# A change to a kernel

A Trainium2 kernel in raw Bass. Each change is traced through the code before it is run; then its result is given, and at the end why.

## The inputs

From the reference program:

~~~python
D_MODEL = 1024
BATCH = 1
SEQ = 256
DEPTH = 1
GRID_W = 64
CTX_LEN = 256
N_MIXERS = 2
N_A_LAYERS = (DEPTH + N_MIXERS - 1) // N_MIXERS
N_B_LAYERS = DEPTH // N_MIXERS
EPS = 1e-6
HG_EXPAND = 128
HG_HEADS = D_MODEL // HG_EXPAND
HG_DK = HG_EXPAND
HG_DV = D_MODEL // HG_HEADS
HG_F = HG_HEADS * HG_DK
CHUNK = 64
D_RNN = D_MODEL
LRU_BLOCKS = 4
LRU_BW = D_RNN // LRU_BLOCKS
LRU_CONV_W = 4
LRU_C = 8.0
D_FF = 2816
FFN_CONV_W = 3
RET_HEADS = 4
RET_DK = 128
RET_DV = 256
RET_CHUNK = 128
SWA_HEADS = 8
SWA_KV_HEADS = 2
SWA_DH = 64
WINDOW = 128
D_FF_2 = 4 * D_MODEL
RET_QK = RET_HEADS * RET_DK
RET_V = RET_HEADS * RET_DV
SWA_Q = SWA_HEADS * SWA_DH
SWA_KV = SWA_KV_HEADS * SWA_DH
IN_SPLITS = (RET_QK, RET_QK, RET_V, RET_V, SWA_Q, SWA_KV, SWA_KV, D_MODEL, D_MODEL)
D_IN = sum(IN_SPLITS)
SPLIT_IDX = tuple(int(i) for i in np.cumsum(IN_SPLITS)[:-1])
_drawn_inputs = setup_inputs
def setup_inputs(seed=0):
    out = dict(first_inputs(seed))
    for name, value in second_inputs(seed + 1).items():
        if name != "x":
            out[name + "_2"] = value
    return out
def setup_inputs(seed=0):
    import zlib
    import numpy as np
    out = dict(_drawn_inputs(seed))
    spreads = {}
    factors = {'hg_lb_logits': 8.0,
     'hg_gnorm': 2.758,
     'ffn_conv_b': 2.94,
     'sinks_2': 3.299,
     'post_mix_norm_2': 3.718,
     'pre_mlp_norm_2': 12.264,
     'post_mlp_norm_2': 15.99}
    for name, (base, spread) in spreads.items():
        noise = np.random.default_rng([zlib.crc32(name.encode()), seed]).standard_normal(out[name].shape)
        drawn = base * np.exp(spread * noise) if base else spread * noise
        out[name] = __import__('jax').numpy.asarray(drawn.astype(out[name].dtype))
    for name, factor in factors.items():
        out[name] = (out[name] * factor).astype(out[name].dtype)
    return out
~~~

## The kernel

This version passes the check below. Parts that the changes do not touch are left out, as marked.

~~~python
from contextlib import ExitStack
import numpy as np
import concourse.bass as bass
from concourse import mybir
F32 = mybir.dt.float32
F32R = mybir.dt.float32r
I32 = mybir.dt.int32
ACT = mybir.ActivationFunctionType
ALU = mybir.AluOpType
AX = mybir.AxisListType.X
P = 128
D = 1024
KT = D // P
T = 256
TC = 2 * T
EPS = 1e-6
RING = 4
AHEAD = 2
ADA = 6 * KT
# ... lines 20 to 30 left out
JF = D_FF // P
# ... lines 32 to 39 left out
N_FFN = N_HOUT + KT
N_IN2 = N_FFN + 3 * JF
TILES_IN2 = 46
# ... lines 43 to 47 left out
T_QS, T_KS, T_VS, T_QR, T_KR, T_VR, T_GR, T_GS, T_GT = 0, 4, 5, 6, 10, 14, 22, 30, 38
# ... lines 49 to 56 left out
CON = {"ident": 0, "ones": P, "scan": 2 * P, "decay": 2 * P + 2 * TC, "dist": 2 * P + 2 * TC + 3 * P * R_HEADS}
# ... lines 58 to 60 left out
def constants():
# ... lines 62 to 64 left out
    scan = np.ones(TC, np.float32)
# ... lines 66 to 85 left out
IDLE = 10
# ... lines 87 to 89 left out
E_QD, E_QE, E_KE, E_KD = 1, 4, 5, 6
TURN_BANKS = (6, 7, 4, 5)
HOUT_BANKS = (0, 1, 2, 4)
LOW_BANKS = (0, 1, 2, 3)
HIGH_BANKS = (4, 5, 6, 7)
# ... lines 95 to 104 stand in the diff
def ret_at(t, after):
    r, off = divmod(t - RET_FIRST - after, 4)
    return r if off == 0 and 0 <= r < R_HEADS else None
V_FIRST = KT + AHEAD
EARLY = KT + 1 + KT
# ... lines 110 to 119 left out
def v_index(t):
    return 0 if t == T_VS else t - T_VR + 1 if T_VR <= t < T_GR else None
class Chunk:
    def __init__(self, base, m=0, i=0, per=0):
        assert per % RING == 0
        self.n = i * per + (base + m)
        self.slot = (base + m) % RING
        self.round = i * (per // RING) + (base + m) // RING
        self.least = base + m
def build(nc, tok_in, cc_in, ada_in, stream_in, par_in, con_in, msk_in, sink_in, post_mix_in, post_mlp_in, out):
    ctx = ExitStack()
    with ctx:
# ... lines 132 to 134 left out
        def S(name):
            if name not in sems:
                sems[name] = ctx.enter_context(nc.semaphore(name))
            return sems[name]
# ... lines 139 to 146 left out
        xres = sb("xres", KT * T)
        tok = sb("tok", KT * TC)
        wide = sb("wide", KT * TC)
        h_hi = sb("h_hi", KT * TC, F32R)
        h_lo = sb("h_lo", KT * TC, F32R)
# ... lines 152 to 156 left out
        psum = [ctx.enter_context(nc.psum_tensor(f"bank{i}", [P, 512], F32)) for i in range(8)]
        ident = con[:, 0:P]
        ones = con[:, P:2 * P]
# ... lines 160 to 174 left out
        eps = tiny(1)
# ... lines 176 to 179 left out
        mod = tiny(ADA)
# ... lines 181 to 184 left out
        eps_sq = tiny(1)
        final_sq = tiny(KT)
        final_pre = tiny(KT)
# ... lines 188 to 201 left out
        rstd = part(TC)
# ... lines 203 to 252 left out
        v_tmp = [part(T) for _ in range(2)]
        silu_g = tok[:, 0:KT * T]
        gate_s = tok[:, KT * T:2 * KT * T]
        def in2_dst(t):
            for first, n, dst in ((T_QS, 4, s_q), (T_KS, 1, s_k), (T_QR, 4, r_q), (T_KR, 4, r_k)):
                if first <= t < first + n:
                    return dst[:, (t - first) * T:(t - first + 1) * T]
            return None
        def gate_dst(t):
            dst, k = (silu_g, t - T_GR) if t < T_GS else (gate_s, t - T_GS) if t < T_GT else (gate_r, t - T_GT)
            return dst[:, k * T:(k + 1) * T]
# ... lines 264 to 300 left out
        def hi(act, c):
            if c.least >= N_ALL:
                return
            n = c.least
            if staged(n) is not None:
                act.wait_ge(S(f"ada_in{staged(n) // 2}"), 16)
            elif n < EARLY:
                act.wait_ge(S(f"loaded{c.slot}"), 16 if n < RING else 32)
            else:
                act.wait_ge(S(f"loaded{c.slot}"), c.round * 16 + (16 - 16 * SKIPPED[c.slot]))
            if n >= RING:
                act.wait_ge(S("multiplied"), c.n - (RING - 1))
            act.activation(w_hi[c.slot][:, :], source(c), ACT.Copy).then_inc(S("split_hi"), 1)
        def source(c):
            return raw[c.slot][:, :] if staged(c.least) is None else ada_raw[staged(c.least)]
        def lo(dve, c):
            if c.least >= N_ALL:
                return
            dve.wait_ge(S("split_hi"), c.n + 1)
            dve.tensor_tensor(w_lo[c.slot][:, :], source(c), w_hi[c.slot][:, :].bitcast(F32),
                              ALU.subtract).then_inc(S("split_lo"), 1)
# ... lines 322 to 326 left out
        def column_tile(pe, c, dst, width, n_tok, halfway=None):
            pe.wait_ge(S("split_lo"), c.n + 1)
            for k in range(KT):
                last = three(pe, dst, c.slot, slice(k * P, k * P + P), h_hi[:, k * width:k * width + n_tok],
                             h_lo[:, k * width:k * width + n_tok], k == 0, k == KT - 1)
                if halfway is not None and k == KT // 2 - 1:
                    halfway()
            last.then_inc(S("multiplied"), 1)
        def first_columns_late(pe, chunks, dsts, input_tiles):
            for c in chunks:
                pe.wait_ge(S("split_lo"), c.n + 1)
            for k in range(KT):
                pe.wait_ge(S("h_hi"), input_tiles + k + 1)
                for c, dst in zip(chunks, dsts):
                    for w in (w_hi, w_lo):
                        pe.matmul(dst, w[c.slot][:, k * P:k * P + P], h_hi[:, k * T:k * T + T], start=k == 0 and w is w_hi,
                                  stop=False, skip_group_check=True)
            for k in range(KT):
                pe.wait_ge(S("h_lo"), input_tiles + k + 1)
                for c, dst in zip(chunks, dsts):
                    last = pe.matmul(dst, w_hi[c.slot][:, k * P:k * P + P], h_lo[:, k * T:k * T + T], start=False,
                                     stop=k == KT - 1, skip_group_check=True)
                    if k == KT - 1:
                        last.then_inc(S("multiplied"), 1)
        def first_columns(pe, chunks, dsts, input_tiles):
            for c in chunks:
                pe.wait_ge(S("split_lo"), c.n + 1)
            for k in range(KT):
                pe.wait_ge(S("h_lo"), input_tiles + k + 1)
                x = slice(k * T, k * T + T)
                for c, dst in zip(chunks, dsts):
                    last = three(pe, dst, c.slot, slice(k * P, k * P + P), h_hi[:, x], h_lo[:, x], k == 0, k == KT - 1)
                    if k == KT - 1:
                        last.then_inc(S("multiplied"), 1)
        def row_tile(pe, c, banks, a_hi, a_lo, first, stop, halfway=None):
            pe.wait_ge(S("split_lo"), c.n + 1)
            for m in range(KT):
                last = three(pe, psum[banks[m // 2]][:, (m % 2) * T:(m % 2) * T + T], c.slot,
                             slice(m * P, m * P + P), a_hi, a_lo, first and m % 2 == 0, stop)
                if stop and m in (1, 3, 5):
                    last.then_inc(S("bank_done"), 1)
                if halfway is not None and m == KT // 2 - 1:
                    halfway()
            last.then_inc(S("multiplied"), 1)
        def row_tokens(pe, chunks, banks, acts, first, stop):
            for c in chunks:
                pe.wait_ge(S("split_lo"), c.n + 1)
            for n in range(4):
                x, w = slice((n // 2) * P, (n // 2) * P + P), slice((n % 2) * 512, (n % 2) * 512 + 512)
                for c, (a_hi, a_lo) in zip(chunks, acts):
                    start, end = first and c is chunks[0], stop and c is chunks[-1]
# ... lines 378 to 381 left out
                    if n == 3:
                        last.then_inc(S("multiplied"), 1)
                if stop and n < 3:
                    last.then_inc(S("bank_done"), 1)
        def wait_bank(engine, product, n_done, b):
            if b < 3:
                engine.wait_ge(S("bank_done"), 3 * product + b + 1)
            else:
                engine.wait_ge(S("multiplied"), n_done)
# ... lines 391 to 398 left out
        def norm_sum(pe, k, bank=7):
            for m in range(KT):
                pe.wait_ge(S("norm_squares"), squares_before(k) + m + 1)
                last = pe.matmul(psum[bank][:, 0:T], ones, wide[:, m * T:m * T + T], start=m == 0, stop=m == KT - 1)
            last.then_inc(S("norm_summed"), 1)
# ... lines 404 to 411 stand in the diff
        def wait_residual(engine, update, m):
            engine.wait_ge(S("residual"), update * KT + m + 1)
        def square_residual(act, update):
            for m in range(KT):
                wait_residual(act, update, m)
                act.activation(wide[:, m * T:m * T + T], xres[:, m * T:m * T + T], ACT.Square).then_inc(S("norm_squares"), 1)
        normed = wide[:, KT * T:2 * KT * T]
        final_rstd = rstd[:, T:2 * T]
        weighted = normed[:, (KT - 1) * T:KT * T]
        def add_weighted_squares(dve, m):
            square = wide[:, m * T:m * T + T]
            dve.wait_ge(S("norm_squares"), KT + m + 1)
            if m == 0:
                dve.wait_ge(S("final_weights"), 2)
                dve.tensor_scalar(weighted, square, final_sq[:, 0:1], None, ALU.mult).then_inc(S("weighted"), 1)
            else:
                dve.wait_ge(S("weighted"), m)
                dve.scalar_tensor_tensor(weighted, square, final_sq[:, m:m + 1], weighted, ALU.mult,
                                         ALU.add).then_inc(S("weighted"), 1)
# ... lines 431 to 450 stand in the diff
                    dve.scalar_tensor_tensor(normed[:, m * T:m * T + T], xres[:, m * T:m * T + T], gain(m), rstd[:, 0:T],
                                             ALU.mult, ALU.mult).then_inc(S("h_full"), 1)
                if m >= behind:
                    t = m - behind
# ... lines 455 to 464 stand in the diff
                    wait_bank(dve, product, n_done, m // 2)
                x = xres[:, m * T:m * T + T]
                dve.scalar_tensor_tensor(x, psum[banks[m // 2]][:, (m % 2) * T:(m % 2) * T + T], gain(m), x,
                                         ALU.mult, ALU.add).then_inc(S("residual"), 1)
                if behind is not None and m >= 2:
                    behind(m - 2)
# ... lines 471 to 476 left out
        def square_tokens(act, i, product, n_done, banks, weight):
            for n in range(4):
                wait_bank(act, product, n_done, n)
                act.activation(by_half(wide, n), psum[banks[n]][:, :], ACT.Square,
                               accum_out=post_sum[i][:, n:n + 1]).then_inc(S("post_squares"), 1)
                if n % 2 == 1:
# ... lines 483 to 486 left out
                    act.activation(r, post_sum[i][:, n:n + 1], ACT.Ln, scale=weight(tile),
                                   bias=post_base[i][:, tile:tile + 1]).then_inc(S("post_rstd"), 1)
                    act.wait_ge(S("post_rstd"), 4 * i + 2 * tile + 1)
                    act.activation(r, r, ACT.Exp, scale=-0.5).then_inc(S("post_rstd"), 1)
        def add_post(dve, i, row, banks, base, factor):
            def scale(n):
# ... lines 493 to 495 left out
            def add(n):
                dve.wait_ge(S("post_scaled"), 4 * i + n + 1)
                dve.scalar_tensor_tensor(by_half(x_tok, n), by_half(normed, n), post_r[i][:, n // 2:n // 2 + 1],
                                         by_half(x_tok, n), ALU.mult, ALU.add).then_inc(S("x_new"), 1)
# ... lines 500 to 503 left out
            scale(0)
            scale(1)
            dve.wait_ge(S("post_rstd"), 4 * i + 2)
            add(0)
            start_sum(1)
            scale(2)
# ... lines 510 to 581 left out
        def _(act):
# ... lines 583 to 586 left out
            act.activation(cs_parts[:, :, 0:2], cs_pairs, ACT.Copy).then_inc(S("cs_hi"), 1)
            log_exp_tables(act)
            def copy_rows(q):
                act.wait_ge(S("multiplied"), ada_number(4 * q + 3) + 1)
                act.activation(mod_rows[q][0:4, :], psum[4 + q][0:4, :], ACT.Copy).then_inc(S("mod_rows"), 1)
            def modulate(k):
                act.wait_ge(S("mod_first"), k // 4 + 1)
                act.wait_ge(S("tok_normed"), k + 1)
                for at, gain, shift in ((k * TC, gain_l, mod), (k * TC + T, gain_c, mod_c)):
                    x = tok[:, at:at + T]
                    act.activation(x, x, ACT.Identity, scale=gain[:, k:k + 1], bias=shift[:, k:k + 1]).then_inc(S("modulated"), 1)
# ... lines 598 to 605 left out
            act.wait_ge(S("eps"), 1)
            act.activation(rstd, psum[1][:, :], ACT.Ln, scale=1.0 / D, bias=eps).then_inc(S("tok_rstd"), 1)
            act.wait_ge(S("tok_rstd"), 1)
            act.activation(rstd, rstd, ACT.Exp, scale=-0.5).then_inc(S("tok_rstd"), 1)
# ... lines 610 to 634 left out
            def move_even(first):
                for i in (first, first + 2):
                    act.wait_ge(S("v_bank"), i // 4 * 3 + i % 4 + 1)
                    move_values(lambda dst, src: act.activation(dst, src, ACT.Copy), i).then_inc(S("v_even"), 1)
# ... lines 639 to 647 left out
            def silu_parts(h, n_done):
                act.wait_ge(S("multiplied"), n_done)
                act.activation(qg_s, psum[2][:, :], ACT.Sigmoid).then_inc(S("qg_sigmoid"), 1)
# ... lines 651 to 653 left out
            def exps(h, old):
# ... lines 655 to 659 left out
                for d in range(2):
                    total = d * TC + (TC - 1 if d == 0 else T)
                    act.activation(e_kd[:, d * TC + T:(d + 1) * TC], b_buf[:, d * TC + T:(d + 1) * TC], ACT.Exp,
                                   scale=-1.0, bias=b_buf[:, total:total + 1]).then_inc(S("exps"), 1)
                act.wait_ge(S("distances"), h * 4 + 2)
                act.activation(e_qe, d1, ACT.Exp).then_inc(S("exps"), 1)
                act.activation(e_ke, d1, ACT.Exp, scale=-1.0).then_inc(S("exps"), 1)
# ... lines 667 to 672 left out
            def out_rstd(h, total):
                act.wait_ge(S("o_summed"), h + 1)
                act.activation(o_rs, total, ACT.Ln, scale=1.0 / P, bias=eps).then_inc(S("o_rstd"), 1)
                act.wait_ge(S("o_rstd"), h * 2 + 1)
                act.activation(o_rs, o_rs, ACT.Exp, scale=-0.5).then_inc(S("o_rstd"), 1)
            def out_hi(h):
                act.wait_ge(S("y_full"), h + 1)
                act.activation(y_hi[:, bass.ds(h * T, T)], y_f, ACT.Copy).then_inc(S("y_hi"), 1)
            def copy_turned(n_done, src, dst):
                act.wait_ge(S("k_turned"), n_done)
                act.activation(dst, src, ACT.Copy).then_inc(S("k_dT"), 1)
            def head(h, at, prev, prev2):
# ... lines 685 to 697 left out
                for d in range(2):
                    act.wait_ge(S("multiplied"), at(d).n + 1)
                    act.activation(f_buf[:, d * TC:(d + 1) * TC], psum[d][:, :], ACT.Sigmoid).then_inc(S("f_sigmoid"), 1)
# ... lines 701 to 709 left out
                act.activation(k_buf, f_buf, ACT.Copy, scale=-1.0, bias=1.0).then_inc(S("k"), 1)
# ... lines 711 to 727 left out
            act.dma_start(by_tile(xres[:, :]), by_tile(tok_in)[:, :, 0:T]).then_inc(S("xres_in"), 16)
# ... lines 729 to 731 left out
            hi(act, Chunk(N_HOUT, 7))
            out_squares(HEADS - 1)
            out_rstd(HEADS - 1, last_sum)
            hi(act, Chunk(N_FFN))
# ... lines 736 to 742 stand in the diff
                if has_old:
                    act.wait_ge(S("u_full"), t - 1)
                for half in range(2):
                    act.activation(conv[p][half], psum[4 + 2 * half + p][:, 0:T], ACT.Identity,
                                   scale=p1("conv_w", t + (2 * JF + half * JF)),
                                   bias=p1("conv_b", t + half * JF)).then_inc(S("conv_mid"), 1)
# ... lines 749 to 751 left out
                act.activation(y_hi[:, s * T:s * T + T], u_f[p], ACT.Copy).then_inc(S("u_hi"), 1)
# ... lines 753 to 764 left out
                    t = FFN_PEEL + u - 1
                    ffn_tile(i * 4 + t, t % 2, t % 4, i * 12 + (ffn_first(t) + 2), True)
                    hi(act, Chunk(ffn_first(FFN_PEEL), 3 * u + 2 + AHEAD, i, 12))
            ffn_tile(JF - 1, (JF - 1) % 2, (JF - 1) % 4, ffn_first(JF - 1) + 2, True)
# ... lines 769 to 793 stand in the diff
                if e >= 2:
                    act.wait_ge(S("p_turned"), e - 1)
                act.activation(s_p[p][:, 0:P], s_b[p][:, 0:P], ACT.Exp, scale=S_DH ** -0.5, bias=s_neg[p][:, 0:1],
                               accum_out=s_sum[p][:, 0:1]).then_inc(S("s_exp"), 1)
                act.activation(s_p[p][:, P:3 * P], s_b[p][:, P:3 * P], ACT.Exp, scale=S_DH ** -0.5,
                               bias=s_neg[p][:, 1:2], accum_out=s_sum[p][:, 1:2]).then_inc(S("s_exp"), 1)
                act.activation(s_sink[p], s_neg[p], ACT.Exp, bias=sink[:, e:e + 1]).then_inc(S("s_exp"), 1)
            def probs_copy(e):
# ... lines 802 to 804 left out
                act.activation(s_pT[e % 2], psum[7][:, 0:3 * P], ACT.Copy).then_inc(S("p_T"), 1)
# ... lines 806 to 810 left out
            def ret_rstd():
# ... lines 812 to 814 left out
                act.activation(r_rs, r_rs, ACT.Exp, scale=-0.5).then_inc(S("r_rstd"), 1)
            def ret_hi(r):
                act.wait_ge(S("r_full"), r + 1)
                x = slice(2 * r * T, 2 * (r + 1) * T)
# ... lines 819 to 833 stand in the diff
                if swa_at(t, 6) == S_HEADS - 1:
                    act.wait_ge(S("swa"), S_HEADS)
                    act.activation(h_hi[:, 8 * T:12 * T], swa, ACT.Copy).then_inc(S("swa_hi"), 1)
                    act.dma_start(post_mix, post_mix_in.partition_broadcast(P)).then_inc(S("post_mix_in"), 16)
                if X_FIRST < t <= X_FIRST + 8 and (t - X_FIRST) % 2 == 1:
                    n = (t - X_FIRST) // 2
                    act.wait_ge(S("x_turned"), n + 1)
                    act.activation(by_half(x_tok, n), psum[V_BANK][:, :], ACT.Copy).then_inc(S("x_copied"), 1)
# ... lines 842 to 844 left out
                if r is not None:
# ... lines 846 to 854 left out
            for m in range(KT):
                act.wait_ge(S("mg_full"), m + 1)
                act.activation(h_hi[:, m * T:m * T + T], gate_r[:, m * T:m * T + T], ACT.Copy).then_inc(S("mg_hi"), 1)
# ... lines 858 to 862 left out
            for m in range(KT):
                act.wait_ge(S("x_back"), 3 + m // 4)
                act.activation(h_hi[:, m * T:m * T + T], psum[m // 2][:, (m % 2) * T:(m % 2) * T + T], ACT.Copy,
                               scale=p1("pre_mlp", m)).then_inc(S("h_hi"), 1)
            def square_x():
                for n in range(4):
                    act.activation(by_half(wide, n), by_half(x_tok, n), ACT.Square,
                                   accum_out=x_sum[:, n:n + 1]).then_inc(S("post_squares"), 1)
            def mlp_tile(t, p, s, n_done, has_old):
                act.wait_ge(S("multiplied"), n_done)
# ... lines 873 to 876 left out
                act.activation(y_hi[:, s * T:s * T + T], u_f[p], ACT.Copy).then_inc(S("m_hi"), 1)
# ... lines 878 to 898 left out
        def _(pe):
            pe.wait_ge(S("eps"), 1)
# ... lines 901 to 906 left out
            def ada(i):
# ... lines 908 to 915 left out
                last.then_inc(S("multiplied"), 1)
# ... lines 917 to 922 left out
            def values(j, halfway=None):
                c, half = Chunk(value_number(j)), j // 4
                pe.wait_ge(S("split_lo"), c.n + 1)
                for b in range(2):
                    k = 2 * (j % 4) + b
                    pe.wait_ge(S("h_lo"), 2 * k + 2)
# ... lines 929 to 938 left out
                last.then_inc(S("multiplied"), 1)
            for i in range(KT):
                ada(i)
                warm(TOPPED[i])
                if i == 3:
                    pe.wait_ge(S("tok_added"), KT - 1)
                    pe.matmul(psum[1][:, :], ones, wide[:, 0:TC], start=True, stop=True).then_inc(S("tok_summed"), 1)
# ... lines 946 to 1090 left out
            norm_sum(pe, 0)
            keep_clock(pe, HOUT_BANKS[0], IDLE)
            def ffn_up(j, p, c, has_old, first=False):
                if first:
                    first_columns(pe, c, [psum[4][:, 0:T], psum[6][:, 0:T]], 2 * KT)
# ... lines 1096 to 1098 left out
                column_tile(pe, c[0], psum[4 + p][:, 0:T], T, T)
                column_tile(pe, c[1], psum[6 + p][:, 0:T], T, T)
            def ffn_down(t, s, c, first, last):
                pe.wait_ge(S("u_lo"), t + 1)
                row_tile(pe, c, LOW_BANKS, y_hi[:, s * T:s * T + T], y_lo[:, s * T:s * T + T], first, last)
# ... lines 1104 to 1108 left out
            with pe.Fori(0, (JF - FFN_PEEL) // 4) as i:
                for u in range(4):
                    j = FFN_PEEL + u
                    c = [Chunk(ffn_first(FFN_PEEL), 3 * u + m, i, 12) for m in range(3)]
                    ffn_up(i * 4 + j, j % 2, c, True)
# ... lines 1114 to 1127 stand in the diff
            def swa_scores(e):
                g, x = e // 4, (e % 4) * T
                rows = slice(S_DH * g, S_DH * g + S_DH)
                if e == 0:
                    pe.wait_ge(S("in2_copied"), T_VS)
# ... lines 1133 to 1145 left out
            def swa_values(e):
                g, q = e // 4, S_DH * (e % 2)
                pe.wait_ge(S("p_T"), e + 1)
                if e == 0:
                    pe.wait_ge(S("v2"), 1)
# ... lines 1151 to 1156 left out
            def turn_x(n):
                pe.wait_ge(S("residual"), 3 * KT)
                pe.wait_ge(S("v2"), 9)
                if n >= 1:
                    pe.wait_ge(S("x_copied"), n)
                for j in range(4):
                    at = (4 * (n % 2) + j) * T + (n // 2) * P
                    last = pe.transpose(psum[V_BANK][:, j * P:j * P + P], xres[:, at:at + P], ident)
# ... lines 1165 to 1190 left out
            def ret_sum(r):
                pe.wait_ge(S("r_added"), r + 1)
                if r == 0:
                    pe.wait_ge(S("p_T"), S_HEADS)
                else:
# ... lines 1196 to 1212 stand in the diff
                    turn_x((t - X_FIRST) // 2)
                for after, step in ((0, swa_scores), (3, turn_probs), (4, swa_values)):
                    if swa_at(t, after) is not None:
                        step(swa_at(t, after))
                for after, step in ((0, ret_scores), (2, ret_values), (4, ret_sum)):
                    if ret_at(t, after) is not None:
# ... lines 1219 to 1222 left out
            for k in range(4):
                x = slice((8 + k) * T, (9 + k) * T)
                row_tile(pe, Chunk(N_SOUT, k), HIGH_BANKS, h_hi[:, x], h_lo[:, x], k == 0, k == 3)
            pe.wait_ge(S("gate"), TILES_IN2 - T_GS)
            pe.wait_ge(S("x_copied"), 4)
            for k in range(KT):
                x = slice(k * T, (k + 1) * T)
                pe.wait_ge(S("r_lo"), k // 2 + 1)
                row_tile(pe, Chunk(N_ROUT, k), LOW_BANKS, y_hi[:, x], y_lo[:, x], k == 0, k == KT - 1)
            def merged(k):
                return h_hi[:, k * T:(k + 1) * T], h_lo[:, k * T:(k + 1) * T]
# ... lines 1234 to 1238 left out
            for n in range(4):
# ... lines 1240 to 1245 left out
                if n == 1:
                    keep_clock(pe, HIGH_BANKS[0], IDLE // 2)
            def mlp_up(j, p, c, has_old):
                if has_old:
                    pe.wait_ge(S("m_relu"), j - 1)
                column_tile(pe, c, psum[4 + p][:, 0:T], T, T)
            def mlp_down(t, s, c, first, last):
                pe.wait_ge(S("m_lo"), t + 1)
                row_tokens(pe, [c], LOW_BANKS, [grown(s)], first, last)
# ... lines 1255 to 1269 left out
        def _(dve):
# ... lines 1271 to 1285 left out
            dve.memset(eps, EPS).then_inc(S("eps"), 1)
            dve.wait_ge(S("cs_hi"), 2)
            dve.tensor_tensor(cs_parts[:, :, 2:4], cs_pairs, cs_parts[:, :, 0:2].bitcast(F32),
                              ALU.subtract).then_inc(S("cs_lo"), 1)
            def quarter(q):
# ... lines 1291 to 1294 left out
                for w, dst in ((0, mod), (1, mod_c)):
                    dve.tensor_tensor(dst[:, x], turned[:, :, w], p1("b_ada", at, 4), ALU.add).then_inc(S("quarter_part"), 1)
# ... lines 1297 to 1307 left out
            def norm_tokens(k):
# ... lines 1309 to 1311 left out
                dve.tensor_tensor(x, x, rstd, ALU.mult).then_inc(S("tok_normed"), 1)
            def split_tokens(k):
                x = slice(k * TC, (k + 1) * TC)
                dve.wait_ge(S("modulated"), 2 * k + 2)
                dve.tensor_copy(h_hi[:, x], tok[:, x]).then_inc(S("h_hi"), 2)
                dve.wait_ge(S("h_hi"), 2 * k + 2)
                dve.tensor_tensor(h_lo[:, x], tok[:, x], h_hi[:, x].bitcast(F32), ALU.subtract).then_inc(S("h_lo"), 2)
            def add_token_squares(n):
                dve.wait_ge(S("tok_squares"), n + 1)
                for k in (2 * n, 2 * n + 1):
                    if k >= 2:
                        dve.wait_ge(S("tok_added"), k - 1)
                    if k >= 1:
                        dve.tensor_tensor(wide[:, 0:TC], wide[:, 0:TC], wide[:, k * TC:(k + 1) * TC], ALU.add).then_inc(S("tok_added"), 1)
# ... lines 1326 to 1332 left out
            dve.tensor_tensor(lb_d[:, 16:32], p1("lb1", 0, 16), lb_m, ALU.subtract).then_inc(S("lb_diff"), 1)
# ... lines 1334 to 1445 left out
            def out_lo(h):
                dve.wait_ge(S("y_hi"), h + 1)
                dve.tensor_tensor(y_lo[:, bass.ds(h * T, T)], y_f, y_hi[:, bass.ds(h * T, T)].bitcast(F32),
                                  ALU.subtract).then_inc(S("y_lo"), 1)
            def forget(h):
                for d in range(2):
                    dve.wait_ge(S("f_sigmoid"), h * 2 + (d + 1))
                    x = f_buf[:, d * TC:(d + 1) * TC]
                    dve.tensor_scalar(x, x, lb_om[:, bass.ds(h + d * HEADS, 1)], lb[:, bass.ds(h + d * HEADS, 1)],
                                      ALU.mult, ALU.add).then_inc(S("f"), 1)
# ... lines 1456 to 1463 left out
            def states(h):
# ... lines 1465 to 1467 left out
                for d in range(2):
                    dve.wait_ge(S("state"), h * 4 + (d + 1))
                    dve.scalar_tensor_tensor(state[:, (2 * d + 1) * P:(2 * d + 2) * P], state[:, 2 * d * P:(2 * d + 1) * P],
                                             e_pair[:, d:d + 1], kv_at(d, 1), ALU.mult, ALU.add).then_inc(S("state"), 1)
            def scan(h):
                dve.wait_ge(S("log_f"), h + 1)
                dve.tensor_tensor_scan(b_buf[:, 0:TC], scan_mask[0], f_buf[:, 0:TC], 0.0, ALU.mult, ALU.add).then_inc(S("scanned"), 1)
                dve.tensor_tensor_scan(b_buf[:, TC:2 * TC][:, ::-1], scan_mask[1], f_buf[:, TC:2 * TC][:, ::-1], 0.0,
                                       ALU.mult, ALU.add).then_inc(S("scanned"), 1)
# ... lines 1477 to 1506 left out
            dve.tensor_tensor(mod[:, late], psum[7][:, 0:GROUPS * KT], p1("b_ada", ADA_FIRST, GROUPS * KT),
                              ALU.add).then_inc(S("mod_late"), 1)
# ... lines 1509 to 1522 left out
            dve.tensor_tensor(mod[:, 4 * KT:ADA], psum[6][:, 0:LATE * KT], p1("b_ada", 4 * KT, LATE * KT),
                              ALU.add).then_inc(S("mod_all"), 1)
# ... lines 1525 to 1529 left out
            dve.tensor_scalar(final_sq, final_sq, EPS, None, ALU.add).then_inc(S("final_weights"), 1)
# ... lines 1531 to 1540 left out
            add_product(dve, lambda m: mod[:, 2 * KT + m:2 * KT + m + 1], 0, N_FFN, HOUT_BANKS)
            dve.wait_ge(S("norm_rstd"), 2 * 1)
            norm_input(dve, 1, lambda m: gain_2[:, m:m + 1], lambda m: mod[:, 3 * KT + m:3 * KT + m + 1])
            def ffn_tile(t, p, s):
                for half in range(2):
# ... lines 1546 to 1548 left out
                    dve.scalar_tensor_tensor(x[:, 1:T], z[:, 0:T - 1], p1("conv_w", t + half * JF), x[:, 1:T],
                                             ALU.mult, ALU.add).then_inc(S("conv_left"), 1)
                for half in range(2):
# ... lines 1552 to 1554 left out
                    dve.scalar_tensor_tensor(x[:, 0:T - 1], z[:, 1:T], p1("conv_w", t + (4 * JF + half * JF)), x[:, 0:T - 1],
                                             ALU.mult, ALU.add).then_inc(S("conv"), 1)
# ... lines 1557 to 1560 left out
                dve.tensor_tensor(y_lo[:, s * T:s * T + T], u_f[p], y_hi[:, s * T:s * T + T].bitcast(F32),
                                  ALU.subtract).then_inc(S("u_lo"), 1)
# ... lines 1563 to 1572 left out
                    lo(dve, Chunk(ffn_first(FFN_PEEL), 3 * u + AHEAD, i, 12))
                    lo(dve, Chunk(ffn_first(FFN_PEEL), 3 * u + 1 + AHEAD, i, 12))
                    t = FFN_PEEL + u - 1
                    ffn_tile(i * 4 + t, t % 2, t % 4)
                    lo(dve, Chunk(ffn_first(FFN_PEEL), 3 * u + 2 + AHEAD, i, 12))
# ... lines 1578 to 1589 stand in the diff
                z = psum[V_BANK][:, 0:T]
                if v == 0:
                    dve.tensor_copy(s_v, z).then_inc(S("v2"), 1)
                else:
                    x = (v - 1) * P
                    dve.tensor_copy(split2(r_v)[:, :, x:x + P], split2(z)).then_inc(S("v2"), 1)
            def centre_values():
                x = r_v.rearrange("p (n e) -> p n e", e=R_DV)
                dve.wait_ge(S("v2"), 9)
                dve.tensor_reduce(v_mean, x, AX, ALU.add).then_inc(S("v_step"), 1)
                dve.wait_ge(S("v_step"), 1)
                dve.tensor_scalar(v_mean, v_mean, 1.0 / R_DV, None, ALU.mult).then_inc(S("v_step"), 1)
                dve.wait_ge(S("v_step"), 2)
# ... lines 1603 to 1611 stand in the diff
                dve.wait_ge(S("s_scores"), e + 1)
                if e >= 2:
                    dve.wait_ge(S("s_exp"), 3 * (e - 1))
                dve.scalar_tensor_tensor(s_b[p], dist, -slope * S_DH ** 0.5, psum[5 + p][:, 0:3 * P], ALU.mult,
                                         ALU.add).then_inc(S("s_biased"), 1)
# ... lines 1617 to 1622 left out
            def softmax_norm(e):
                p = e % 2
                dve.wait_ge(S("s_exp"), 3 * e + 3)
                dve.tensor_tensor(s_den[p], s_sum[p], s_sink[p], ALU.add).then_inc(S("s_den"), 1)
# ... lines 1627 to 1629 left out
                for x, b in ((slice(0, P), 0), (slice(P, 3 * P), 1)):
# ... lines 1631 to 1641 left out
            def ret_gate(r):
                dve.wait_ge(S("r_squares"), r + 1)
                x = slice(2 * r * T, 2 * (r + 1) * T)
                dve.wait_ge(S("g_silu"), 2 * r + 2)
                dve.tensor_tensor(r_t[:, x], psum[4][:, :], silu_g[:, x], ALU.mult).then_inc(S("r_gated"), 1)
            def ret_add(r):
                dve.wait_ge(S("r_squares"), r + 1)
                dve.tensor_tensor(r_sq[:, 0:T], r_sq[:, 0:T], r_sq[:, T:2 * T], ALU.add).then_inc(S("r_added"), 1)
            def ret_mean(r):
                dve.wait_ge(S("r_summed"), r + 1)
                dve.tensor_scalar(r_rs[:, r * T:r * T + T], psum[7][:, 0:T], 1.0 / R_DV, EPS, ALU.mult,
                                  ALU.add).then_inc(S("r_mean"), 1)
# ... lines 1654 to 1657 left out
                dve.tensor_tensor(x, x, over_tiles(r_rs[:, r * T:r * T + T], 2), ALU.mult).then_inc(S("r_full"), 1)
            def ret_lo(r):
                x = slice(2 * r * T, 2 * (r + 1) * T)
                dve.wait_ge(S("r_hi"), r + 1)
                dve.tensor_tensor(y_lo[:, x], r_t[:, x], y_hi[:, x].bitcast(F32), ALU.subtract).then_inc(S("r_lo"), 1)
# ... lines 1663 to 1678 stand in the diff
                if swa_at(t, 7) == S_HEADS - 1:
                    dve.wait_ge(S("swa_hi"), 1)
                    dve.tensor_tensor(h_lo[:, 8 * T:12 * T], swa, h_hi[:, 8 * T:12 * T].bitcast(F32),
                                      ALU.subtract).then_inc(S("swa_lo"), 1)
                for after, step in ((1, ret_decay), (4, ret_add), (4, ret_gate), (5, ret_mean)):
                    if ret_at(t, after) is not None:
# ... lines 1685 to 1687 left out
            for n in range(N_SOUT, N_MOUT):
# ... lines 1689 to 1695 left out
                if n == N_ROUT:
                    dve.wait_ge(S("gate"), KT)
# ... lines 1698 to 1703 left out
            dve.wait_ge(S("gate"), 2 * KT)
            for m in range(KT + 2):
# ... lines 1706 to 1710 left out
                if 1 <= m <= KT:
                    x = gate_r[:, (m - 1) * T:m * T]
                    dve.wait_ge(S("ret_gated"), m)
                    dve.tensor_tensor(x, x, gate_s[:, (m - 1) * T:m * T], ALU.add).then_inc(S("mg_full"), 1)
                if m >= 2:
                    x = slice((m - 2) * T, (m - 1) * T)
                    dve.wait_ge(S("mg_hi"), m - 1)
                    dve.tensor_tensor(h_lo[:, x], gate_r[:, x], h_hi[:, x].bitcast(F32), ALU.subtract).then_inc(S("mg_lo"), 1)
# ... lines 1719 to 1728 left out
            for m in range(KT):
                dve.wait_ge(S("h_hi"), 4 * KT + m + 2 - m % 2)
                x = slice(m * T, m * T + T)
                dve.scalar_tensor_tensor(h_lo[:, x], psum[m // 2][:, (m % 2) * T:(m % 2) * T + T], p1("pre_mlp", m),
                                         h_hi[:, x].bitcast(F32), ALU.mult, ALU.subtract).then_inc(S("h_lo"), 1)
            def mean_square_x():
                dve.wait_ge(S("post_squares"), 8)
                dve.tensor_tensor(x_rsq, x_sum[:, 0:4:2], x_sum[:, 1:4:2], ALU.add).then_inc(S("post_step"), 1)
                dve.wait_ge(S("post_step"), 3)
                dve.tensor_scalar(x_rsq, x_rsq, 1.0 / D, EPS, ALU.mult, ALU.add).then_inc(S("post_step"), 1)
# ... lines 1739 to 1744 left out
            def mlp_tile(t, p, s):
# ... lines 1746 to 1748 left out
                dve.tensor_tensor(y_lo[:, s * T:s * T + T], u_f[p], y_hi[:, s * T:s * T + T].bitcast(F32),
                                  ALU.subtract).then_inc(S("m_lo"), 1)
# ... lines 1751 to 1833 left out
~~~

## The check

Each version is built for the chip and then run in the instruction-level simulator with its race detector on. The run must end, and the outputs must be finite and agree with the reference within bounds. A version can fail by a data race, a semaphore race, a deadlock, NaN or inf, wrong values, a read of memory that it has not written, or a refusal by the build. The simulator fills memory that was never written with NaN and refuses most reads of bytes that still belong to an earlier tile. The race detector takes semaphore waits and drains, with what follows from them, as order. Queue order serves between TensorE's matmuls and transposes, except in the row-tile case below; on another engine it does not order a compute instruction's write after an earlier compute instruction's read, whatever the distance. It also counts as data races, when nothing orders them, two engines on one PSUM bank and 32-partition quadrant, reads included; two matmuls from different row tiles of one tiling mode into one bank and quadrant; and two Pool instructions in which different Q7 cores both read or both write the same 16 partitions, the cores being counted from each operand's start partition. A wait on an engine's compute instruction covers its earlier compute instructions. Most reads of SBUF or PSUM bytes last written under another tensor's name are refused, padding included.

## Change 1, to the kernel above

~~~diff
--- before.py
+++ after.py
@@ -95,10 +95,17 @@
 FFN_PEEL = 6
 MLP_PEEL = 4
 X_FIRST = T_GR + 6
+PLAIN_FIRST = 5
+RESIDUAL_FIRST = PLAIN_FIRST + KT + 2
 SWA_FIRST = T_QR
 RET_FIRST = SWA_FIRST + 2 * S_HEADS + 2
-IN2_BANKS = 3
 V_BANK = 3
+def in2_bank(t):
+    return (0, 1, 2, 4, 5)[t] if t < 5 else (t + 1) % 3
+def bank_before(t):
+    return None if t < 5 else t - 5 if t < 8 else t - 3
+def copied_at(t):
+    return () if t < 3 else (0, 1) if t == 3 else (2, 3) if t == 4 else (t - 1,)
 def swa_at(t, after):
     e, odd = divmod(t - SWA_FIRST - after, 2)
     return e if odd == 0 and 0 <= e < S_HEADS else None
@@ -404,8 +411,8 @@
         def keep_clock(pe, bank, n):
             for _ in range(n):
                 pe.matmul(psum[bank][:, 0:P], ones, ones, start=True, stop=True, skip_group_check=True)
-        def norm_rstd(act, k, bank=7, dst=rstd[:, 0:T], eps=eps):
-            act.wait_ge(S("norm_summed"), k + 1)
+        def norm_rstd(act, k, summed, bank=7, dst=rstd[:, 0:T], eps=eps):
+            act.wait_ge(S("norm_summed"), summed)
             act.activation(dst, psum[bank][:, 0:T], ACT.Ln, scale=1.0 / D, bias=eps).then_inc(S("norm_rstd"), 1)
             act.wait_ge(S("norm_rstd"), 2 * k + 1)
             act.activation(dst, dst, ACT.Exp, scale=-0.5).then_inc(S("norm_rstd"), 1)
@@ -431,20 +438,35 @@
         def weighted_sum(pe):
             pe.wait_ge(S("weighted"), KT)
             pe.matmul(psum[6][:, 0:T], ones, weighted, start=True, stop=True).then_inc(S("norm_summed"), 1)
+        def add_plain_squares(dve, m):
+            dve.wait_ge(S("norm_squares"), KT + m + 1)
+            if m >= 2:
+                dve.wait_ge(S("plain"), m - 1)
+            dve.tensor_tensor(wide[:, 0:T], wide[:, 0:T], wide[:, m * T:m * T + T], ALU.add).then_inc(S("plain"), 1)
+        def plain_sum(pe):
+            pe.wait_ge(S("plain"), KT - 1)
+            pe.wait_ge(S("v2"), 1)
+            pe.matmul(psum[V_BANK][:, 0:T], ones, wide[:, 0:T], start=True, stop=True).then_inc(S("norm_summed"), 1)
         def scale_residual(dve, m):
             x = xres[:, m * T:m * T + T]
             if m == 0:
-                dve.wait_ge(S("norm_rstd"), 2 * 2)
+                dve.wait_ge(S("norm_rstd"), 2 * 3)
             dve.scalar_tensor_tensor(x, x, p1("final", m), final_rstd, ALU.mult, ALU.mult).then_inc(S("residual"), 1)
-        def split_h_hi(act, q, shift=None):
+        def split_h_hi(act, q, shift):
             for m in range(KT):
                 act.wait_ge(S("h_full"), (q - 1) * KT + m + 1)
                 x, dst = normed[:, m * T:m * T + T], h_hi[:, m * T:m * T + T]
-                if shift is None:
-                    act.activation(dst, x, ACT.Copy).then_inc(S("h_hi"), 1)
-                else:
-                    act.activation(dst, x, ACT.Identity, bias=shift(m)).then_inc(S("h_hi"), 1)
-        def norm_input(dve, q, gain, shift=None):
+                act.activation(dst, x, ACT.Identity, bias=shift(m)).then_inc(S("h_hi"), 1)
+        def scaled_hi(act, update, m):
+            x = slice(m * T, m * T + T)
+            wait_residual(act, update, m)
+            act.activation(h_hi[:, x], xres[:, x], ACT.Copy, scale=final_pre[:, m:m + 1]).then_inc(S("h_hi"), 1)
+        def scaled_lo(dve, q, m):
+            x = slice(m * T, m * T + T)
+            dve.wait_ge(S("h_hi"), (q + 1) * KT + m + 1)
+            dve.scalar_tensor_tensor(h_lo[:, x], xres[:, x], final_pre[:, m:m + 1], h_hi[:, x].bitcast(F32), ALU.mult,
+                                     ALU.subtract).then_inc(S("h_lo"), 1)
+        def norm_input(dve, q, gain, shift):
             behind = 2
             for m in range(KT + behind):
                 if m < KT:
@@ -455,10 +477,7 @@
                     x, dst = normed[:, t * T:t * T + T], h_lo[:, t * T:t * T + T]
                     high = h_hi[:, t * T:t * T + T].bitcast(F32)
                     dve.wait_ge(S("h_hi"), (q + 1) * KT + t + 1)
-                    if shift is None:
-                        dve.tensor_tensor(dst, x, high, ALU.subtract).then_inc(S("h_lo"), 1)
-                    else:
-                        dve.scalar_tensor_tensor(dst, x, shift(t), high, ALU.add, ALU.subtract).then_inc(S("h_lo"), 1)
+                    dve.scalar_tensor_tensor(dst, x, shift(t), high, ALU.add, ALU.subtract).then_inc(S("h_lo"), 1)
         def add_product(dve, gain, product, n_done, banks, behind=None):
             for m in range(KT):
                 if m % 2 == 0:
@@ -736,7 +755,7 @@
             out_hi(HEADS - 1)
             hi(act, Chunk(N_FFN, 1))
             square_residual(act, 0)
-            norm_rstd(act, 0)
+            norm_rstd(act, 0, 1)
             split_h_hi(act, 1, lambda m: mod[:, 3 * KT + m:3 * KT + m + 1])
             def ffn_tile(t, p, s, n_done, has_old):
                 act.wait_ge(S("multiplied"), n_done)
@@ -769,25 +788,22 @@
             hi(act, Chunk(N_IN2 - 2, AHEAD))
             hi(act, Chunk(N_IN2 - 1, AHEAD))
             log_exp_tables(act)
+            hi(act, Chunk(N_IN2, AHEAD))
+            for m in range(KT):
+                scaled_hi(act, 1, m)
             square_residual(act, 1)
-            norm_rstd(act, 1, dst=final_rstd)
-            norm_rstd(act, 2, bank=6, eps=eps_sq)
-            split_h_hi(act, 2)
-            def evacuate(t):
-                act.wait_ge(S("multiplied"), N_IN2 + t + 1)
-                z = psum[t % IN2_BANKS][:, 0:T]
-                dst = in2_dst(t)
-                if dst is not None:
-                    act.activation(dst, z, ACT.Copy).then_inc(S("in2_copied"), 1)
-                elif t < T_GR:
-                    v = v_index(t)
-                    if v >= 2:
-                        act.wait_ge(S("v2_turned"), v - 1)
-                    act.activation(v_tmp[v % 2], z, ACT.Copy).then_inc(S("in2_copied"), 1)
-                elif t < T_GS:
-                    act.activation(gate_dst(t), z, ACT.Sigmoid).then_inc(S("g_sigmoid"), 1)
+            hi(act, Chunk(N_IN2, 1 + AHEAD))
+            def gate_sigmoid(t):
+                act.wait_ge(S("in2_copied"), t + 1)
+                if t < T_GS:
+                    g = t - T_GR
+                    if g < 2:
+                        act.wait_ge(S("v2_turned"), 9)
+                    else:
+                        act.wait_ge(S("g_silu"), g - 1)
+                    act.activation(v_tmp[g % 2], gate_dst(t), ACT.Sigmoid).then_inc(S("g_sigmoid"), 1)
                 else:
-                    act.activation(gate_dst(t), z, ACT.Sigmoid).then_inc(S("gate"), 1)
+                    act.activation(gate_dst(t), gate_dst(t), ACT.Sigmoid).then_inc(S("gate"), 1)
             def softmax_exp(e):
                 p = e % 2
                 act.wait_ge(S("s_neg"), e + 1)
@@ -819,15 +835,19 @@
                 act.activation(y_hi[:, x], r_t[:, x], ACT.Copy).then_inc(S("r_hi"), 1)
             act.wait_ge(S("small_in"), 32)
             for t in range(TILES_IN2 + 1):
-                if t < TILES_IN2:
+                if 2 <= t < TILES_IN2:
                     hi(act, Chunk(N_IN2, t + AHEAD))
+                if t == 3:
+                    norm_rstd(act, 1, 2, bank=6, eps=eps_sq)
+                if t == PLAIN_FIRST + KT + 1:
+                    norm_rstd(act, 2, 3, bank=V_BANK, dst=final_rstd)
                 e = swa_at(t, 2)
                 if e is not None:
                     softmax_exp(e)
                 if t == T_GR + 1:
                     act.preload_act_table_set("sigmoid_and_others")
-                if t >= 1:
-                    evacuate(t - 1)
+                if t - 1 >= T_GR:
+                    gate_sigmoid(t - 1)
                 e = swa_at(t, 4)
                 if e is not None:
                     probs_copy(e)
@@ -1114,14 +1134,13 @@
                     ffn_down(i * 4 + (j - 2), (j - 2) % 4, c[2], False, False)
             for t in range(JF - 2, JF):
                 ffn_down(t, t % 4, Chunk(N_IN2 - JF + t), False, t == JF - 1)
-            norm_sum(pe, 1)
-            weighted_sum(pe)
-            keep_clock(pe, LOW_BANKS[0], IDLE)
             def turn_values(t):
                 v = v_index(t)
                 pe.wait_ge(S("in2_copied"), t + 1)
                 if v >= 1:
                     pe.wait_ge(S("v2"), v)
+                if v == 1:
+                    pe.wait_ge(S("norm_rstd"), 2 * 2 + 1)
                 for b in range(2):
                     last = pe.transpose(psum[V_BANK][:, b * P:b * P + P], v_tmp[v % 2][:, b * P:b * P + P], ident)
                 last.then_inc(S("v2_turned"), 1)
@@ -1196,17 +1215,17 @@
                     pe.wait_ge(S("r_mean"), r)
                 pe.matmul(psum[7][:, 0:T], ones, r_sq[:, 0:T], start=True, stop=True).then_inc(S("r_summed"), 1)
             for t in range(TILES_IN2):
-                old = t - IN2_BANKS
-                if 0 <= old < T_GR:
-                    pe.wait_ge(S("in2_copied"), old + 1)
-                elif T_GR <= old < T_GS:
-                    pe.wait_ge(S("g_silu"), old - T_GR + 1)
-                elif old >= T_GS:
-                    pe.wait_ge(S("gate"), old - T_GS + 1)
+                if bank_before(t) is not None:
+                    pe.wait_ge(S("in2_copied"), bank_before(t) + 1)
                 if t == 0:
-                    first_columns(pe, [Chunk(N_IN2), Chunk(N_IN2, 1)], [psum[0][:, 0:T], psum[1][:, 0:T]], 3 * KT)
+                    pe.wait_ge(S("residual"), KT + 4)
+                    first_columns_late(pe, [Chunk(N_IN2), Chunk(N_IN2, 1)], [psum[in2_bank(i)][:, 0:T] for i in range(2)], 3 * KT)
                 elif t >= 2:
-                    column_tile(pe, Chunk(N_IN2, t), psum[t % IN2_BANKS][:, 0:T], T, T)
+                    column_tile(pe, Chunk(N_IN2, t), psum[in2_bank(t)][:, 0:T], T, T)
+                if t == 3:
+                    weighted_sum(pe)
+                if t == PLAIN_FIRST + KT:
+                    plain_sum(pe)
                 if t >= 1 and v_index(t - 1) is not None:
                     turn_values(t - 1)
                 if X_FIRST <= t < X_FIRST + 8 and (t - X_FIRST) % 2 == 0:
@@ -1578,12 +1597,25 @@
             ffn_tile(JF - 1, (JF - 1) % 2, (JF - 1) % 4)
             lo(dve, Chunk(N_IN2 - 2, AHEAD))
             lo(dve, Chunk(N_IN2 - 1, AHEAD))
-            add_product(dve, lambda m: mod[:, 5 * KT + m:5 * KT + m + 1], 1, N_IN2, LOW_BANKS,
-                        lambda m: add_weighted_squares(dve, m))
-            add_weighted_squares(dve, KT - 2)
-            add_weighted_squares(dve, KT - 1)
-            dve.wait_ge(S("norm_rstd"), 2 * 3)
-            norm_input(dve, 2, lambda m: final_pre[:, m:m + 1])
+            add_product(dve, lambda m: mod[:, 5 * KT + m:5 * KT + m + 1], 1, N_IN2, LOW_BANKS)
+            for m in range(KT):
+                scaled_lo(dve, 2, m)
+            lo(dve, Chunk(N_IN2, AHEAD))
+            lo(dve, Chunk(N_IN2, 1 + AHEAD))
+            for m in range(KT):
+                add_weighted_squares(dve, m)
+            def evacuate(t):
+                if t == 0:
+                    dve.wait_ge(S("norm_rstd"), 2 * 2)
+                dve.wait_ge(S("multiplied"), N_IN2 + t + 1)
+                v = v_index(t)
+                if v is not None:
+                    dst = v_tmp[v % 2]
+                    if v >= 2:
+                        dve.wait_ge(S("v2_turned"), v - 1)
+                else:
+                    dst = in2_dst(t) if t < T_GR else gate_dst(t)
+                dve.tensor_tensor(dst, psum[in2_bank(t)][:, 0:T], rstd[:, 0:T], ALU.mult).then_inc(S("in2_copied"), 1)
             def values2(t):
                 v = v_index(t)
                 dve.wait_ge(S("v2_turned"), v + 1)
@@ -1603,9 +1635,9 @@
                 dve.tensor_tensor(x, x, v_mean.rearrange("p (n o) -> p n o", o=1).broadcast_to([P, 8, R_DV]),
                                   ALU.subtract).then_inc(S("v_step"), 1)
             def silu(t):
-                x = gate_dst(t)
-                dve.wait_ge(S("g_sigmoid"), t - T_GR + 1)
-                dve.tensor_tensor(x, psum[t % IN2_BANKS][:, 0:T], x, ALU.mult).then_inc(S("g_silu"), 1)
+                g, x = t - T_GR, gate_dst(t)
+                dve.wait_ge(S("g_sigmoid"), g + 1)
+                dve.tensor_tensor(x, v_tmp[g % 2], x, ALU.mult).then_inc(S("g_silu"), 1)
             def softmax_max(e):
                 p = e % 2
                 slope = 2.0 ** (-8.0 / S_HEADS * (e + 1))
@@ -1663,16 +1695,20 @@
             dve.tensor_scalar(sink_neg, sink[:, :], -1.0, None, ALU.mult).then_inc(S("sink_neg"), 1)
             dve.wait_ge(S("sink_neg"), 1)
             for t in range(TILES_IN2 + 1):
-                if t < TILES_IN2:
+                if 2 <= t < TILES_IN2:
                     lo(dve, Chunk(N_IN2, t + AHEAD))
-                if t < KT:
-                    scale_residual(dve, t)
+                for old in copied_at(t):
+                    evacuate(old)
+                if PLAIN_FIRST <= t < PLAIN_FIRST + KT - 1:
+                    add_plain_squares(dve, t - PLAIN_FIRST + 1)
+                if RESIDUAL_FIRST <= t < RESIDUAL_FIRST + KT:
+                    scale_residual(dve, t - RESIDUAL_FIRST)
                 if t >= 2 and v_index(t - 2) is not None:
                     values2(t - 2)
                 if t == T_GR + 2:
                     centre_values()
-                if T_GR <= t - 1 < T_GS:
-                    silu(t - 1)
+                if T_GR <= t - 2 < T_GS:
+                    silu(t - 2)
                 for after, step in ((1, softmax_max), (2, softmax_norm), (5, swa_copy)):
                     if swa_at(t, after) is not None:
                         step(swa_at(t, after))
~~~

### Trace

1. Hunks in order.
- Constants: `in2_bank`, `bank_before`, `copied_at`, `PLAIN_FIRST` = 5, `RESIDUAL_FIRST` = 15; `IN2_BANKS` goes.
- `norm_rstd` takes an explicit `norm_summed` count.
- New `add_plain_squares`/`plain_sum` (wide[:, 0:T], V_BANK = 3, semaphore `plain`); `scale_residual` waits 2*3.
- `scaled_hi`/`scaled_lo` fill h_hi/h_lo straight from xres with final_pre; the `shift is None` arms go.
- ACT: early hi/square order, `gate_sigmoid` through v_tmp, two `norm_rstd` calls inside the loop.
- PE: sums moved into the loop, `first_columns_late`, new bank waits.
- DVE: `evacuate` multiplies by rstd[:, 0:T]; silu one trip later.

2. Algebra. The old path multiplied x·final·pre by the per-token factor in `norm_input`, before the matmul. The new one multiplies W·(x·final·pre) by one per-token factor afterwards. That factor comes from bank 6, whose weights include `final_sq, final_sq, EPS, None, ALU.add`, with eps_sq. With 1/rf² = mean x² + eps, the factor is 1/sqrt(mean(f²x²) + eps·mean x² + eps²), which is right if eps_sq is eps squared (its write is left out). The old input had no shift, so the scale commutes with the matmul. Tokens run along the free dimension of both bank and rstd, so the elementwise multiply matches.

3. Norm counts. norm 0 leaves norm_summed 1 and norm_rstd 2. `weighted_sum` makes 2; `norm_rstd(act, 1, 2, bank=6, eps=eps_sq)` waits 2, then norm_rstd 3, 4, into rstd[:, 0:T]. `plain_sum` makes 3; k = 2 waits 3, then 5, 6, into final_rstd. `evacuate(0)` waits 4 and `scale_residual` waits 6. Both fit.

4. split_tokens gives 16 and split_h_hi 1 gives 24. `scaled_lo` waits 24+m+1; `first_columns_late(..., 3 * KT)` waits 24+k+1 on h_hi, then on h_lo. Are old h_hi readers finished when scaled_hi writes? It waits residual 8+m+1, whose DVE instruction waits bank_done of the final row tile, or `multiplied`. That is after all ffn_up matmuls, and the Trainium skill's TensorE page says matmuls complete in program order. Closed, and scaled_lo inherits it through h_hi.

5. Banks on entry. Tiles 0 and 1 write banks 0 and 1 after residual KT+4 = 12: update 1, m = 0..3, exactly the readers of those banks. Tile 2 (bank 2) comes after all eight h_hi waits, hence after residual 16. Tiles 3 and 4 take banks 4 and 5, last read in the FFN by ACT and DVE. Tile 3 waits split_lo for N_IN2+3; `lo(dve, Chunk(N_IN2, 1 + AHEAD))` follows every ffn_tile on DVE, and its split_hi follows those on ACT. Closed for tile 4 too.

6. Bank reuse. t=5: bank 0, waits in2_copied 1; t=6: bank 1, 2; t=7: bank 2, 3; t=8: bank 0, waits tile 5; t=45: bank 1, waits tile 42, same bank. copied_at covers 0,1 | 2,3 | 4 | 5 … 45 at trip 46, in order, so the count names the tile.

7. T_VS is 5 and T_QR is 6, so swa_scores(0) runs at PE t=6 and takes bank 5 (`psum[5+p]`). Could it hit tile 4's unread product? `pe.wait_ge(S("in2_copied"), T_VS)` wants 5, i.e. tiles 0..4 copied, and evacuate(0) already waited norm_rstd 4, so bank 6 is read as well. That wait closes banks 4, 5 and 6 alike.

8. V_BANK. Value 0 turns at PE t=6 and is copied at DVE t=7. plain_sum at t=13 waits `v2` 1 and `plain` 7. ACT's Ln reads bank 3 at trip 14. The next writer is turn_values(14) at t=15, and `if v == 1` waits norm_rstd 5, the Ln itself.

9. wide. add_plain_squares writes wide[:, 0:T], read earlier on DVE by add_weighted_squares(0). DVE queue order does not cover this, but m=1 waits `weighted` 1, before any plain add. From m=2 the wait on `plain` m-1 orders the read and write of the sum. The other operands are only read. Whether any s_ or r_ buffer shares wide cannot be read here, since their allocation is left out.

10. Deadlock over the first trips. ACT before the loop: hi(+2) needs multiplied N_IN2-1; scaled_hi needs residual; hi(+3) needs N_IN2. DVE: add_product, scaled_lo, lo(+2), lo(+3), weighted. PE: tiles 0/1, 2, 3, then weighted_sum, which depends on that pre-loop work only. DVE t=3 runs lo(+5), where ACT needs multiplied N_IN2+2; evacuate then needs norm_rstd 4 from ACT trip 3, after PE's sum. Tile 4 needs lo from DVE t=2. No loop closes.

11. Middle trips. plain reaches 7 at DVE t=11, before PE t=13. ACT t=14 waits for that sum ahead of softmax_exp(3); PE's t=13 sum precedes its own softmax steps, so it needs nothing from ACT t=14. DVE t=15 scale_residual needs norm_rstd 6. Residual reaches 24 at t=22; turn_x starts at 28. DVE t-2 copies tile t-3 and supplies lo(t), as PE t requires.

12. Gates. gate_sigmoid(22) at ACT t=23 waits in2_copied 23 and v2_turned 9; nine values are turned by PE t=22, so v_tmp is free. g ≥ 2 waits g_silu g-1, the silu of g-2, which read the same v_tmp. silu(22) at DVE t=24 waits g_sigmoid 1. Last silu(29) is at t=31; ret_gate(0), at t=28 (RET_FIRST is 24), wants g_silu 2, and silu(23) ran at t=25. For r=3 at t=40 it wants 8, long done. Gates 30..45 give `gate` 16, the count PE waits for. The in-place ACT pass follows in2_copied.

13. Other changed reads. scale_residual overwrites xres, read by ACT scaled_hi and square: norm_rstd 6 follows them on ACT; DVE's scaled_lo is covered by its waits on weighted. final_pre on ACT: the writing line is left out; if it is on DVE, the residual wait covers it. New writers into r_q, gate_r and the like: evacuate waits multiplied of tile t, which follows split_lo and split_hi of that chunk, so older ACT, DVE and PE uses are behind it.

14. Legality. evacuate has one PSUM input and one SBUF input on VectorE; scaled_hi uses a [P,1] scale; banks 3 and 6 are read by ScalarE. The PSUM accesses are allowed by the PSUM page, which permits one PSUM tensor input for VectorE.

15. Weighing. No printed line gives a fault. Riskiest new access: the plain sum's reuse of bank 3 between values, closed by `pe.wait_ge(S("norm_rstd"), 2 * 2 + 1)`. What remains is unseen aliasing of wide, now live until t=13. The version is expected to pass.

Verdict before the run: it passes the check (chance of passing: 82 in 100).

### Result

The version passed the check.

## Why change 1 passed

A near version failed with a data race:

~~~text
PsumBankConflict: PSUM bank conflict (core 0): PE WRITE(bank7) and the earlier Activation READ(bank7) both use PSUM bank 7, partitions 0-31, and nothing orders them: the earlier instruction is Activation instruction #459 and engine PE is only synchronized with Activation instructions through #453.
Prior Instruction I-1230 : ACT Activation wait:S[pv]>=1 out=[dt.float32@arena_set+9728:[[14080, 128], [1, 384]]] in=[dt.float32@bank7_set:[[512, 128], [1, 384]], 0, 1, 0] func=ActivationFunctionType.Copy  update:S[p_T]++1
[cut]
~~~

From that version to this one:

~~~diff
--- before.py
+++ after.py
@@ -96,5 +96,5 @@
 MLP_PEEL = 4
 X_FIRST = T_GR + 6
-PLAIN_FIRST = 6
+PLAIN_FIRST = 5
 RESIDUAL_FIRST = PLAIN_FIRST + KT + 2
 SWA_FIRST = T_QR
@@ -446,5 +446,6 @@
         def plain_sum(pe):
             pe.wait_ge(S("plain"), KT - 1)
-            pe.matmul(psum[7][:, 0:T], ones, wide[:, 0:T], start=True, stop=True).then_inc(S("norm_summed"), 1)
+            pe.wait_ge(S("v2"), 1)
+            pe.matmul(psum[V_BANK][:, 0:T], ones, wide[:, 0:T], start=True, stop=True).then_inc(S("norm_summed"), 1)
         def scale_residual(dve, m):
             x = xres[:, m * T:m * T + T]
@@ -840,5 +841,5 @@
                     norm_rstd(act, 1, 2, bank=6, eps=eps_sq)
                 if t == PLAIN_FIRST + KT + 1:
-                    norm_rstd(act, 2, 3, dst=final_rstd)
+                    norm_rstd(act, 2, 3, bank=V_BANK, dst=final_rstd)
                 e = swa_at(t, 2)
                 if e is not None:
@@ -1139,4 +1140,6 @@
                 if v >= 1:
                     pe.wait_ge(S("v2"), v)
+                if v == 1:
+                    pe.wait_ge(S("norm_rstd"), 2 * 2 + 1)
                 for b in range(2):
                     last = pe.transpose(psum[V_BANK][:, b * P:b * P + P], v_tmp[v % 2][:, b * P:b * P + P], ident)
~~~

The easiest place to break is the PSUM bank lent to `plain_sum` while attention is already running. In the near version that bank was 7, with `PLAIN_FIRST = 6`, so the sum sat at PE trip 14, ahead of that trip's `swa_values(2)`. Bank 7 also carries the turned probabilities: `turn_probs(2)` is issued at trip 13, and ACT copies `psum[7][:, 0:3 * P]` out. PE last waited on `p_T` at 2, for `turn_probs(2)` at trip 13; its wait for 3 stands behind the sum. The message's ACT read with `update:S[p_T]++1` is therefore likely the copy for e = 2. That pair was left unordered.

This version uses bank 3, idle between value 0 and value 1. `pe.wait_ge(S("v2"), 1)` puts the sum after the VectorE copy of value 0. `pe.wait_ge(S("norm_rstd"), 2 * 2 + 1)` holds the transpose of value 1 until ACT's Ln has read the sum. With `PLAIN_FIRST = 5` the sum falls at trip 13, two trips before that transpose.

The deciding rule, in the message and the Trainium skill's PSUM page alike: a TensorE write and a ScalarE read of one bank and quadrant must be ordered.

On a chip. No chip run of this version is shown, and a pass in the simulator leaves that open.

The trace in hindsight. The forecast was right. Step 8 decided it: sum at PE trip 13, Ln at ACT trip 14, next bank 3 transpose at trip 15 behind `norm_rstd` 5. These numbers recount correctly, as do the bank reuse in step 6 and the trips in steps 11 and 12. Steps 2, 9 and 13 rested partly on left-out lines: the value of eps_sq, what shares wide, and who writes final_pre. The pass settles those doubts for the simulator only. Step 8 did not ask why bank 3 was used rather than bank 7; the near run shows the reason.

To carry over. When a reduction is moved into a pipelined loop and borrows a PSUM bank, list that bank's other users at that trip, then find one wait that puts the earlier reader before the new write and one that puts the new reader before the next write.
